# Single-pass bodies inside two-trip loops on three engines, and a finer last-batch split with the early sums moved to a transpose slot

A Trainium2 kernel in Tile, reviewed for correctness before it was run.

## The reference

~~~python
import numpy as np
def setup_inputs():
    B, N = 8, 2176
    return {
        "a": np.random.randn(B, N, N).astype(np.float32),
        "b": np.random.randn(B, N, N).astype(np.float32),
    }
def reference(a, b):
    prod = np.matmul(a, b)
    traces = np.diagonal(prod, axis1=1, axis2=2).sum(axis=-1)
    return traces.astype(np.float32)
import numpy as _np_drawn
_drawn = setup_inputs
def setup_inputs():
    _np_drawn.random.seed(228853995)
    return _drawn()
~~~

## The kernel before

This version passed the check below.

~~~python
from contextlib import ExitStack
import concourse.bass as bass
import concourse.tile as tile
from concourse import mybir
from concourse._compat import with_exitstack
class Counted:
    def __init__(self, nc, name):
        self.sem, self.count = nc.alloc_semaphore(name), 0
    def by(self, ins, n=1):
        ins.then_inc(self.sem, n)
        self.count += n
        return self.count
@with_exitstack
def tile_matmul_trace_kernel(
    ctx: ExitStack,
    tc: tile.TileContext,
    a: bass.AP,
    b: bass.AP,
    out: bass.AP,
):
    nc = tc.nc
    P = 128
    BATCH, N, N2 = a.shape
    assert N == N2 and N % P == 0
    NT = N // P
    SIX, FIVE = 6, 5
    TWICE = 2 * SIX
    assert TWICE + FIVE == NT
    LAST = BATCH - 1
    bf16 = mybir.dt.bfloat16
    f32 = mybir.dt.float32
    MUL, ADD = mybir.AluOpType.mult, mybir.AluOpType.add
    SLOTS = 3
    HALF = 8 * P
    const = ctx.enter_context(tc.tile_pool(name="const", bufs=1))
    big = ctx.enter_context(tc.tile_pool(name="big", bufs=1))
    psum = ctx.enter_context(tc.tile_pool(name="psum", bufs=1, space=bass.MemoryType.PSUM))
    at = big.tile([P, NT, N], bf16, tag="at")
    a_six = big.tile([P, TWICE, N], bf16, tag="a_six")
    b_six = big.tile([P, TWICE, N], bf16, tag="b_six")
    five = big.tile([P, FIVE, N], bf16, tag="five")
    identity32 = const.tile([P, P], f32, tag="identity32")
    identity16 = const.tile([P, P], bf16, tag="identity16")
    ones = const.tile([P, 1], f32, tag="ones")
    sums = const.tile([P, 2 * LAST], f32, tag="sums")
    late = const.tile([P, 8], f32, tag="late")
    diagonal = const.tile([P, P], bf16, tag="diagonal")
    result = const.tile([P, BATCH], f32, tag="result")
    slots = [psum.tile([P, 8, P], f32, tag=f"aT{k}", name=f"aT{k}") for k in range(SLOTS)]
    trace_ps = psum.tile([P, P], f32, tag="trace")
    total = psum.tile([1, 2 * LAST + 8], f32, tag="total")
    groups = [(0, SIX), (SIX * P, SIX), (TWICE * P, FIVE)]
    def tiles_of(rows, start, m):
        words = rows.bitcast(f32)
        dst = at[:, :, start:start + P * m].rearrange("q v (p r) -> q v p r", r=m)
        pairs, singles = [], []
        for first, bm in groups:
            v = first // P
            if bm % 2 == 0:
                for t in range(bm // 2):
                    pairs.append((v + 2 * t, first // 2 + t, bm // 2))
            else:
                singles += [(v + r, first + r, bm) for r in range(bm)]
        for v, c0, step in pairs:
            yield (
                [(f32, r, words[:, r, c0:c0 + step * (P - 1) + 1:step]) for r in range(m)],
                dst[:, v:v + 2, :, :],
                lambda ps: ps[:, 0:m, :].bitcast(bf16).rearrange("q r (p s) -> q s p r", s=2),
            )
        each = 16 // m
        for at0 in range(0, len(singles), each):
            some = singles[at0:at0 + each]
            yield (
                [
                    (bf16, n * m + r, rows[:, r, c0:c0 + step * (P - 1) + 1:step])
                    for n, (_, c0, step) in enumerate(some) for r in range(m)
                ],
                dst[:, some[0][0]:some[0][0] + len(some), :, :],
                lambda ps, k=len(some): ps.bitcast(bf16).rearrange("q a b -> q (a b)")[
                    :, 0:k * m * P
                ].rearrange("q (n r p) -> q n p r", r=m, p=P),
            )
    six_tiles = [
        t for g in range(2)
        for t in tiles_of(a_six[:, g * SIX:(g + 1) * SIX, :], g * SIX * P, SIX)
    ]
    five_tiles = list(tiles_of(five, TWICE * P, FIVE))
    tiles = five_tiles + six_tiles
    EACH, HEAD = len(tiles), len(five_tiles)
    SECOND = HEAD + len(six_tiles) // 2
    on_vector = [n for n in range(EACH) if n % 4 == 3]
    on_scalar = [n for n in range(EACH) if n % 4 != 3]
    def flat(t):
        return t.rearrange("p r k -> p (r k)")
    def six(src):
        return src[0:TWICE * P, :].rearrange("(g p r) k -> p g (r k)", g=2, r=SIX)
    def rows_of(src, start, m, r0, r1):
        return src[start:start + P * m, :].rearrange("(p r) k -> p (r k)", r=m)[:, r0 * N:r1 * N]
    by_twos = "p (g r) k -> p g (r k)"
    def last_b(v):
        if v < TWICE:
            return b_six[:, v, :]
        return five[:, v - TWICE, :]
    class Piece:
        def __init__(self, v0, v1, lo=0, hi=N, parts=((0, P),)):
            self.v0, self.v1, self.lo, self.hi, self.parts = v0, v1, lo, hi, parts
            t, base = (b_six, 0) if v0 < TWICE else (five, TWICE)
            start, m = next((s, m) for s, m in groups if s <= v0 * P < s + m * P)
            r0, r1 = v0 - start // P, v1 - start // P
            assert r1 <= m and (v1 - v0 == 1 or (lo, hi) == (0, N))
            self.dst = flat(t[:, v0 - base:v1 - base, :])[:, lo:hi + (v1 - v0 - 1) * N]
            src = b[LAST, start:start + P * m, :].rearrange("(p r) k -> p (r k)", r=m)
            self.src = src[:, r0 * N + lo:(r1 - 1) * N + hi]
    pieces = [
        Piece(0, 3), Piece(3, 6), Piece(6, 9), Piece(9, 12), Piece(12, 14),
        Piece(14, 15, parts=((0, 8), (8, 120), (120, P))), Piece(15, 16),
        Piece(16, 17, 4 * P, N), Piece(16, 17, P, 4 * P), Piece(16, 17, 0, P),
    ]
    shares = [
        (0, N, 0), (0, N, 0), (0, N, 0), (0, N, 0), (0, 0, 6), (0, N, 0), (HALF, N, 2),
        (4 * P, 8 * P, 0), (0, 0, 0), (0, 0, 0),
    ]
    words, middle = flat(b_six[:, 0:2, :].bitcast(f32)), N // 2
    nc.scalar.dma_start(out=words, in_=rows_of(a[0], TWICE * P, FIVE, 0, 1))
    nc.scalar.copy(out=five[:, 0, :middle], in_=words[:, :middle])
    nc.vector.tensor_copy(out=five[:, 0, middle:], in_=words[:, middle:])
    with tc.tile_critical(no_gpsimd_drain=True) as section:
        def counted(name):
            return Counted(nc, name)
        d_a6, d_a5, d_b6, d_b5 = (counted(f"load_{x}") for x in ("a6", "a5", "b6", "b5"))
        d_half = [counted(f"half{g}") for g in range(2)]
        d_late = [counted(f"late{n}") for n in range(len(pieces))]
        zeros, ready = counted("zeros"), counted("ready")
        moved, made = nc.alloc_semaphore("moved"), nc.alloc_semaphore("made")
        free = [nc.alloc_semaphore(f"free{k}") for k in range(SLOTS)]
        scalar_done, vector_done = counted("scalar_done"), counted("vector_done")
        product, early, added = counted("product"), counted("early"), counted("added")
        parts, summed, resulted = counted("parts"), counted("summed"), counted("resulted")
        stored, idle = counted("stored"), nc.alloc_semaphore("idle")
        gp = nc.gpsimd
        arrivals = []
        def fetch(count, dst, src, opens=0):
            reached = count.by(gp.dma_start(out=dst, in_=src), 16)
            if opens:
                arrivals.append((count.sem, reached, opens))
        for n in range(BATCH):
            if n == 0:
                fetch(d_a5, flat(five[:, 1:FIVE, :]), rows_of(a[0], TWICE * P, FIVE, 1, FIVE), 1)
            else:
                gp.wait_ge(product.sem, 2 * n - 1)
                fetch(d_a5, flat(five), rows_of(a[n], TWICE * P, FIVE, 0, FIVE), 1)
                gp.wait_ge(made, EACH * n)
            if n < LAST:
                fetch(d_a6, a_six.rearrange(by_twos, g=2), six(a[n]), 2)
            else:
                for g in range(2):
                    fetch(
                        d_half[g], flat(a_six[:, g * SIX:(g + 1) * SIX, :]),
                        rows_of(a[n], g * SIX * P, SIX, 0, SIX), 1,
                    )
            if n == 0:
                tc.wait_critical_data_deps()
                gp.wait_ge(zeros.sem, 2)
                for t in (identity32, identity16):
                    ready.by(gp.affine_select(
                        out=t, in_=t, compare_op=mybir.AluOpType.not_equal, fill=1.0, base=0,
                        pattern=[[-1, P]], channel_multiplier=1,
                    ))
            if n < LAST:
                gp.wait_ge(made, EACH * n + HEAD)
                fetch(d_b5, flat(five), rows_of(b[n], TWICE * P, FIVE, 0, FIVE))
                if n:
                    gp.wait_ge(product.sem, 2 * n)
                fetch(d_b6, b_six.rearrange(by_twos, g=2), six(b[n]))
                continue
            gp.wait_ge(product.sem, 2 * n)
            for k, piece in enumerate(pieces):
                if piece.v0 == TWICE:
                    gp.wait_ge(made, EACH * n + HEAD)
                for p0, p1 in piece.parts:
                    fetch(d_late[k], piece.dst[p0:p1], piece.src[p0:p1])
        for _ in range(20):
            gp.sem_inc(idle)
        gp.drain()
        sp = nc.sync
        for sem, reached, opens in arrivals:
            sp.wait_ge(sem, reached)
            sp.sem_inc(moved, opens)
        pe = nc.tensor
        pe.wait_ge(ready.sem, 3)
        for k in range(SLOTS):
            pe.sem_inc(free[k])
        with pe.Fori(0, BATCH):
            for n, (moves, _, _) in enumerate(tiles):
                if n in (0, HEAD, SECOND):
                    pe.wait_ge(moved, 1).then_inc(moved, -1)
                ps = slots[n % SLOTS]
                pe.wait_ge(free[n % SLOTS], 1).then_inc(free[n % SLOTS], -1)
                for dtype, place, src in moves:
                    if dtype == f32:
                        last = pe.transpose(ps[:, place, :], src, identity32)
                    else:
                        ps16 = ps.bitcast(bf16).rearrange("q a b -> q (a b)")
                        last = pe.transpose(ps16[:, place * P:(place + 1) * P], src, identity16)
                last.then_inc(made, 1)
        pe.wait_ge(product.sem, 2 * LAST)
        early.by(pe.matmul(total[:, 0:2 * LAST], ones, sums, start=True, stop=True))
        pe.wait_ge(scalar_done.sem, BATCH)
        pe.wait_ge(vector_done.sem, BATCH)
        work = []
        for k, (piece, (lo, hi, more)) in enumerate(zip(pieces, shares)):
            mine = []
            for v in range(piece.v0, piece.v1):
                row = last_b(v)
                for c in range(piece.lo, piece.hi, P):
                    if not lo <= c < hi:
                        mine.append((k, at[:, v, c:c + P], row[:, c:c + P]))
            work += mine
            if more:
                x = at[:, piece.v1 - 1, :]
                work += [(k, x[:, 0:P], x[:, 0:4 * P])] * more
        waited, real = -1, [w for w in work if w[2].shape[-1] == P]
        for w in work:
            k, x, y = w
            if k != waited:
                pe.wait_ge(d_late[k].sem, d_late[k].count)
                waited = k
            if y.shape[-1] == P:
                ins = pe.matmul(trace_ps, x, y, start=w is real[0], stop=w is real[-1])
            else:
                pe.matmul(slots[0][:, 0:4, :], x, y, start=True, stop=True)
        added.by(ins)
        act = nc.scalar
        for n in range(BATCH):
            for t in on_scalar:
                _, dst, view = tiles[t]
                if t == on_scalar[0] and n:
                    act.wait_ge(product.sem, 2 * n)
                act.wait_ge(made, EACH * n + t + 1)
                ins = act.copy(out=dst, in_=view(slots[t % SLOTS]))
                if t != on_scalar[-1]:
                    ins.then_inc(free[t % SLOTS], 1)
                else:
                    scalar_done.by(ins)
        dve = nc.vector
        ready.by(dve.memset(ones, 1.0))
        for t in (identity32, identity16):
            zeros.by(dve.memset(t, 0.0))
        def multiply_reduce(x, y, acc, out=None):
            return dve.tensor_tensor_reduce(
                out=x if out is None else out, in0=x, in1=y, scale=1.0, scalar=0.0,
                op0=MUL, op1=ADD, accum_out=acc,
            )
        for n in range(BATCH):
            for t in on_vector:
                _, dst, view = tiles[t]
                if t == on_vector[0] and n:
                    dve.wait_ge(product.sem, 2 * n)
                dve.wait_ge(made, EACH * n + t + 1)
                ins = dve.tensor_copy(out=dst, in_=view(slots[t % SLOTS]))
                if t != on_vector[-1]:
                    ins.then_inc(free[t % SLOTS], 1)
                else:
                    vector_done.by(ins)
            dve.wait_ge(vector_done.sem, n + 1).then_inc(free[on_vector[-1] % SLOTS], 1)
            dve.wait_ge(scalar_done.sem, n + 1).then_inc(free[on_scalar[-1] % SLOTS], 1)
            if n == LAST:
                continue
            for k, (load, t, v0) in enumerate(((d_b5, five, TWICE), (d_b6, b_six, 0))):
                dve.wait_ge(load.sem, 16 * (n + 1))
                product.by(multiply_reduce(
                    flat(at[:, v0:v0 + t.shape[1], :]), flat(t), sums[:, 2 * n + k:2 * n + k + 1],
                ))
        dve.wait_ge(early.sem, 1)
        dve.reduce_sum(
            out=result[:1, 0:LAST],
            in_=total[:, 0:2 * LAST].rearrange("o (b n) -> o b n", n=2),
            axis=mybir.AxisListType.X,
        )
        cols = 0
        for k, (piece, (lo, hi, _)) in enumerate(zip(pieces, shares)):
            if hi > lo:
                dve.wait_ge(d_late[k].sem, d_late[k].count)
                t, base = (b_six, 0) if piece.v0 < TWICE else (five, TWICE)
                if piece.v1 - piece.v0 > 1:
                    x = flat(at[:, piece.v0:piece.v1, :])
                    y = flat(t[:, piece.v0 - base:piece.v1 - base, :])
                else:
                    x, y = at[:, piece.v0, lo:hi], last_b(piece.v0)[:, lo:hi]
                parts.by(multiply_reduce(x, y, late[:, cols:cols + 1]))
                cols += 1
        dve.wait_ge(added.sem, 1)
        parts.by(multiply_reduce(identity32, trace_ps, late[:, cols:cols + 1], out=diagonal))
        cols += 1
        pe.wait_ge(parts.sem, cols)
        summed.by(pe.matmul(
            total[:, 2 * LAST:2 * LAST + cols], ones, late[:, :cols], start=True, stop=True,
        ))
        dve.wait_ge(summed.sem, 1)
        resulted.by(dve.reduce_sum(
            out=result[:1, LAST:], in_=total[:, 2 * LAST:2 * LAST + cols],
            axis=mybir.AxisListType.X,
        ))
        sp.wait_ge(resulted.sem, 1)
        stored.by(sp.dma_start(
            out=out.rearrange("(a b) -> a b", a=1), in_=result[:1, :],
        ), 16)
    landed = gp.to_reg(16)
    awaited = gp.wait_ge(stored.sem, landed).then_inc(stored.sem, 1)
    tc.add_manual_dep(
        awaited.ins, section.name,
        mybir.DependencyInfo(mybir.DependencyClass.NoSync, mybir.DependencyReason.DATA),
    )
_INS = ['a', 'b']
_OUTS = [((8,), 'float32')]
def kernel(**inputs):
    import numpy as _np
    import concourse.bacc as _bacc
    import concourse.tile as _tile
    from concourse import mybir as _mybir
    from concourse.bass_utils import run_bass_kernel_spmd as _run
    nc = _bacc.Bacc("TRN2", target_bir_lowering=False, num_devices=1)
    arrays, args = {}, []
    for name in _INS:
        a = _np.ascontiguousarray(inputs[name])
        if a.dtype.kind in "iu":
            a = a.astype(_np.int64)
        arrays[f"in_{name}_dram"] = a
        args.append(nc.dram_tensor(f"in_{name}_dram", a.shape, _mybir.dt.from_np(a.dtype), kind="ExternalInput").ap())
    for i, (shape, dtype) in enumerate(_OUTS):
        dt = _mybir.dt.from_np(_np.dtype(dtype))
        args.append(nc.dram_tensor(f"out_{i}_dram", shape, dt, kind="ExternalOutput").ap())
    with _tile.TileContext(nc) as tc:
        tile_matmul_trace_kernel(tc, *args)
    r = _run(nc, [arrays], core_ids=[0])
    got = tuple(r.results[0][f"out_{i}_dram"] for i in range(len(_OUTS)))
    return got[0]
~~~

## The change

The change reshapes the instruction streams of GpSimd, TensorE and VectorE. Each long body is put inside a `Fori(0, 2)` guarded by `If(turn)`, so one trip jumps over it and the other runs it; the twenty padding increments on `idle` are dropped. The last batch's loads of `b` become eleven pieces instead of ten, and most rows go to VectorE, leaving fewer TensorE matmuls for the last batch. The column sums for the first seven batches move behind that tail work into `early_ps`, a corner of `slots[1]`, and one fp32 matmul against `identity32` keeps TensorE busy between pieces.

~~~diff
--- before.py
+++ after.py
@@ -42,14 +42,15 @@
     identity32 = const.tile([P, P], f32, tag="identity32")
     identity16 = const.tile([P, P], bf16, tag="identity16")
     ones = const.tile([P, 1], f32, tag="ones")
     sums = const.tile([P, 2 * LAST], f32, tag="sums")
-    late = const.tile([P, 8], f32, tag="late")
+    late = const.tile([P, 10], f32, tag="late")
     diagonal = const.tile([P, P], bf16, tag="diagonal")
     result = const.tile([P, BATCH], f32, tag="result")
     slots = [psum.tile([P, 8, P], f32, tag=f"aT{k}", name=f"aT{k}") for k in range(SLOTS)]
     trace_ps = psum.tile([P, P], f32, tag="trace")
-    total = psum.tile([1, 2 * LAST + 8], f32, tag="total")
+    total = psum.tile([1, 10], f32, tag="total")
+    early_ps = slots[1][:1, 0, 0:2 * LAST]
     groups = [(0, SIX), (SIX * P, SIX), (TWICE * P, FIVE)]
     def tiles_of(rows, start, m):
         words = rows.bitcast(f32)
         dst = at[:, :, start:start + P * m].rearrange("q v (p r) -> q v p r", r=m)
@@ -111,16 +112,15 @@
             self.dst = flat(t[:, v0 - base:v1 - base, :])[:, lo:hi + (v1 - v0 - 1) * N]
             src = b[LAST, start:start + P * m, :].rearrange("(p r) k -> p (r k)", r=m)
             self.src = src[:, r0 * N + lo:(r1 - 1) * N + hi]
     pieces = [
-        Piece(0, 3), Piece(3, 6), Piece(6, 9), Piece(9, 12), Piece(12, 14),
-        Piece(14, 15, parts=((0, 8), (8, 120), (120, P))), Piece(15, 16),
+        Piece(0, 3), Piece(3, 6), Piece(6, 8), Piece(8, 10), Piece(10, 12), Piece(12, 14),
+        Piece(14, 15), Piece(15, 16),
         Piece(16, 17, 4 * P, N), Piece(16, 17, P, 4 * P), Piece(16, 17, 0, P),
     ]
-    shares = [
-        (0, N, 0), (0, N, 0), (0, N, 0), (0, N, 0), (0, 0, 6), (0, N, 0), (HALF, N, 2),
-        (4 * P, 8 * P, 0), (0, 0, 0), (0, 0, 0),
-    ]
+    all_rows = [(p.v0, p.v1, 0, N) for p in pieces]
+    shares = all_rows[:5] + [(12, 13, 0, N), all_rows[6], (15, 16, HALF, N), (16, 17, 4 * P, 8 * P), None, None]
+    WARM = 5
     words, middle = flat(b_six[:, 0:2, :].bitcast(f32)), N // 2
     nc.scalar.dma_start(out=words, in_=rows_of(a[0], TWICE * P, FIVE, 0, 1))
     nc.scalar.copy(out=five[:, 0, :middle], in_=words[:, :middle])
     nc.vector.tensor_copy(out=five[:, 0, middle:], in_=words[:, middle:])
@@ -135,63 +135,59 @@
         free = [nc.alloc_semaphore(f"free{k}") for k in range(SLOTS)]
         scalar_done, vector_done = counted("scalar_done"), counted("vector_done")
         product, early, added = counted("product"), counted("early"), counted("added")
         parts, summed, resulted = counted("parts"), counted("summed"), counted("resulted")
-        stored, idle = counted("stored"), nc.alloc_semaphore("idle")
+        stored = counted("stored")
         gp = nc.gpsimd
         arrivals = []
         def fetch(count, dst, src, opens=0):
             reached = count.by(gp.dma_start(out=dst, in_=src), 16)
             if opens:
                 arrivals.append((count.sem, reached, opens))
-        for n in range(BATCH):
-            if n == 0:
-                fetch(d_a5, flat(five[:, 1:FIVE, :]), rows_of(a[0], TWICE * P, FIVE, 1, FIVE), 1)
-            else:
-                gp.wait_ge(product.sem, 2 * n - 1)
-                fetch(d_a5, flat(five), rows_of(a[n], TWICE * P, FIVE, 0, FIVE), 1)
-                gp.wait_ge(made, EACH * n)
-            if n < LAST:
-                fetch(d_a6, a_six.rearrange(by_twos, g=2), six(a[n]), 2)
-            else:
-                for g in range(2):
-                    fetch(
-                        d_half[g], flat(a_six[:, g * SIX:(g + 1) * SIX, :]),
-                        rows_of(a[n], g * SIX * P, SIX, 0, SIX), 1,
-                    )
-            if n == 0:
-                tc.wait_critical_data_deps()
-                gp.wait_ge(zeros.sem, 2)
-                for t in (identity32, identity16):
-                    ready.by(gp.affine_select(
-                        out=t, in_=t, compare_op=mybir.AluOpType.not_equal, fill=1.0, base=0,
-                        pattern=[[-1, P]], channel_multiplier=1,
-                    ))
-            if n < LAST:
-                gp.wait_ge(made, EACH * n + HEAD)
-                fetch(d_b5, flat(five), rows_of(b[n], TWICE * P, FIVE, 0, FIVE))
-                if n:
-                    gp.wait_ge(product.sem, 2 * n)
-                fetch(d_b6, b_six.rearrange(by_twos, g=2), six(b[n]))
-                continue
-            gp.wait_ge(product.sem, 2 * n)
-            for k, piece in enumerate(pieces):
-                if piece.v0 == TWICE:
+        with gp.Fori(0, 2) as turn, gp.If(turn):
+            for n in range(BATCH):
+                if n == 0:
+                    fetch(d_a5, flat(five[:, 1:FIVE, :]), rows_of(a[0], TWICE * P, FIVE, 1, FIVE), 1)
+                else:
+                    gp.wait_ge(product.sem, 2 * n - 1)
+                    fetch(d_a5, flat(five), rows_of(a[n], TWICE * P, FIVE, 0, FIVE), 1)
+                    gp.wait_ge(made, EACH * n)
+                if n < LAST:
+                    fetch(d_a6, a_six.rearrange(by_twos, g=2), six(a[n]), 2)
+                else:
+                    for g in range(2):
+                        fetch(
+                            d_half[g], flat(a_six[:, g * SIX:(g + 1) * SIX, :]),
+                            rows_of(a[n], g * SIX * P, SIX, 0, SIX), 1,
+                        )
+                if n == 0:
+                    tc.wait_critical_data_deps()
+                    gp.wait_ge(zeros.sem, 2)
+                    for t in (identity32, identity16):
+                        ready.by(gp.affine_select(
+                            out=t, in_=t, compare_op=mybir.AluOpType.not_equal, fill=1.0, base=0,
+                            pattern=[[-1, P]], channel_multiplier=1,
+                        ))
+                if n < LAST:
                     gp.wait_ge(made, EACH * n + HEAD)
-                for p0, p1 in piece.parts:
-                    fetch(d_late[k], piece.dst[p0:p1], piece.src[p0:p1])
-        for _ in range(20):
-            gp.sem_inc(idle)
+                    fetch(d_b5, flat(five), rows_of(b[n], TWICE * P, FIVE, 0, FIVE))
+                    if n:
+                        gp.wait_ge(product.sem, 2 * n)
+                    fetch(d_b6, b_six.rearrange(by_twos, g=2), six(b[n]))
+                    continue
+                gp.wait_ge(product.sem, 2 * n)
+                for k, piece in enumerate(pieces):
+                    if piece.v0 == TWICE:
+                        gp.wait_ge(made, EACH * n + HEAD)
+                    for p0, p1 in piece.parts:
+                        fetch(d_late[k], piece.dst[p0:p1], piece.src[p0:p1])
         gp.drain()
         sp = nc.sync
         for sem, reached, opens in arrivals:
             sp.wait_ge(sem, reached)
             sp.sem_inc(moved, opens)
         pe = nc.tensor
-        pe.wait_ge(ready.sem, 3)
-        for k in range(SLOTS):
-            pe.sem_inc(free[k])
-        with pe.Fori(0, BATCH):
+        def transposes():
             for n, (moves, _, _) in enumerate(tiles):
                 if n in (0, HEAD, SECOND):
                     pe.wait_ge(moved, 1).then_inc(moved, -1)
                 ps = slots[n % SLOTS]
@@ -202,35 +198,36 @@
                     else:
                         ps16 = ps.bitcast(bf16).rearrange("q a b -> q (a b)")
                         last = pe.transpose(ps16[:, place * P:(place + 1) * P], src, identity16)
                 last.then_inc(made, 1)
-        pe.wait_ge(product.sem, 2 * LAST)
-        early.by(pe.matmul(total[:, 0:2 * LAST], ones, sums, start=True, stop=True))
+        with pe.Fori(0, 2) as turn:
+            with pe.If(turn):
+                pe.wait_ge(ready.sem, 3)
+                for k in range(SLOTS):
+                    pe.sem_inc(free[k])
+                with pe.Fori(0, BATCH):
+                    transposes()
         pe.wait_ge(scalar_done.sem, BATCH)
         pe.wait_ge(vector_done.sem, BATCH)
         work = []
-        for k, (piece, (lo, hi, more)) in enumerate(zip(pieces, shares)):
-            mine = []
+        for k, (piece, share) in enumerate(zip(pieces, shares)):
+            v0, v1, lo, hi = share or (0, 0, 0, 0)
             for v in range(piece.v0, piece.v1):
-                row = last_b(v)
                 for c in range(piece.lo, piece.hi, P):
-                    if not lo <= c < hi:
-                        mine.append((k, at[:, v, c:c + P], row[:, c:c + P]))
-            work += mine
-            if more:
-                x = at[:, piece.v1 - 1, :]
-                work += [(k, x[:, 0:P], x[:, 0:4 * P])] * more
-        waited, real = -1, [w for w in work if w[2].shape[-1] == P]
-        for w in work:
-            k, x, y = w
+                    if not (v0 <= v < v1 and lo <= c < hi):
+                        work.append((k, at[:, v, c:c + P], last_b(v)[:, c:c + P]))
+        waited = -1
+        for n, (k, x, y) in enumerate(work):
             if k != waited:
+                if waited == WARM:
+                    held = at[:, pieces[WARM].v1 - 1, 0:8 * P].bitcast(f32)
+                    pe.matmul(slots[0][:, 0:4, :], identity32, held, start=True, stop=True)
                 pe.wait_ge(d_late[k].sem, d_late[k].count)
                 waited = k
-            if y.shape[-1] == P:
-                ins = pe.matmul(trace_ps, x, y, start=w is real[0], stop=w is real[-1])
-            else:
-                pe.matmul(slots[0][:, 0:4, :], x, y, start=True, stop=True)
+            ins = pe.matmul(trace_ps, x, y, start=n == 0, stop=n == len(work) - 1)
         added.by(ins)
+        pe.wait_ge(product.sem, 2 * LAST)
+        early.by(pe.matmul(early_ps, ones, sums, start=True, stop=True))
         act = nc.scalar
         for n in range(BATCH):
             for t in on_scalar:
                 _, dst, view = tiles[t]
@@ -250,57 +247,56 @@
             return dve.tensor_tensor_reduce(
                 out=x if out is None else out, in0=x, in1=y, scale=1.0, scalar=0.0,
                 op0=MUL, op1=ADD, accum_out=acc,
             )
-        for n in range(BATCH):
-            for t in on_vector:
-                _, dst, view = tiles[t]
-                if t == on_vector[0] and n:
-                    dve.wait_ge(product.sem, 2 * n)
-                dve.wait_ge(made, EACH * n + t + 1)
-                ins = dve.tensor_copy(out=dst, in_=view(slots[t % SLOTS]))
-                if t != on_vector[-1]:
-                    ins.then_inc(free[t % SLOTS], 1)
+        with dve.Fori(0, 2) as turn, dve.If(turn):
+            for n in range(BATCH):
+                for t in on_vector:
+                    _, dst, view = tiles[t]
+                    if t == on_vector[0] and n:
+                        dve.wait_ge(product.sem, 2 * n)
+                    dve.wait_ge(made, EACH * n + t + 1)
+                    ins = dve.tensor_copy(out=dst, in_=view(slots[t % SLOTS]))
+                    if t != on_vector[-1]:
+                        ins.then_inc(free[t % SLOTS], 1)
+                    else:
+                        vector_done.by(ins)
+                dve.wait_ge(vector_done.sem, n + 1).then_inc(free[on_vector[-1] % SLOTS], 1)
+                dve.wait_ge(scalar_done.sem, n + 1).then_inc(free[on_scalar[-1] % SLOTS], 1)
+                if n == LAST:
+                    continue
+                for k, (load, t, v0) in enumerate(((d_b5, five, TWICE), (d_b6, b_six, 0))):
+                    dve.wait_ge(load.sem, 16 * (n + 1))
+                    product.by(multiply_reduce(
+                        flat(at[:, v0:v0 + t.shape[1], :]), flat(t), sums[:, 2 * n + k:2 * n + k + 1],
+                    ))
+        cols = 0
+        for k, share in enumerate(shares):
+            if share:
+                v0, v1, lo, hi = share
+                dve.wait_ge(d_late[k].sem, d_late[k].count)
+                t, base = (b_six, 0) if v0 < TWICE else (five, TWICE)
+                if v1 - v0 > 1:
+                    x = flat(at[:, v0:v1, :])
+                    y = flat(t[:, v0 - base:v1 - base, :])
                 else:
-                    vector_done.by(ins)
-            dve.wait_ge(vector_done.sem, n + 1).then_inc(free[on_vector[-1] % SLOTS], 1)
-            dve.wait_ge(scalar_done.sem, n + 1).then_inc(free[on_scalar[-1] % SLOTS], 1)
-            if n == LAST:
-                continue
-            for k, (load, t, v0) in enumerate(((d_b5, five, TWICE), (d_b6, b_six, 0))):
-                dve.wait_ge(load.sem, 16 * (n + 1))
-                product.by(multiply_reduce(
-                    flat(at[:, v0:v0 + t.shape[1], :]), flat(t), sums[:, 2 * n + k:2 * n + k + 1],
-                ))
-        dve.wait_ge(early.sem, 1)
-        dve.reduce_sum(
-            out=result[:1, 0:LAST],
-            in_=total[:, 0:2 * LAST].rearrange("o (b n) -> o b n", n=2),
-            axis=mybir.AxisListType.X,
-        )
-        cols = 0
-        for k, (piece, (lo, hi, _)) in enumerate(zip(pieces, shares)):
-            if hi > lo:
-                dve.wait_ge(d_late[k].sem, d_late[k].count)
-                t, base = (b_six, 0) if piece.v0 < TWICE else (five, TWICE)
-                if piece.v1 - piece.v0 > 1:
-                    x = flat(at[:, piece.v0:piece.v1, :])
-                    y = flat(t[:, piece.v0 - base:piece.v1 - base, :])
-                else:
-                    x, y = at[:, piece.v0, lo:hi], last_b(piece.v0)[:, lo:hi]
+                    x, y = at[:, v0, lo:hi], last_b(v0)[:, lo:hi]
                 parts.by(multiply_reduce(x, y, late[:, cols:cols + 1]))
                 cols += 1
         dve.wait_ge(added.sem, 1)
         parts.by(multiply_reduce(identity32, trace_ps, late[:, cols:cols + 1], out=diagonal))
         cols += 1
+        dve.wait_ge(early.sem, 1)
+        dve.reduce_sum(
+            out=result[:1, 0:LAST],
+            in_=early_ps.rearrange("o (b n) -> o b n", n=2),
+            axis=mybir.AxisListType.X,
+        )
         pe.wait_ge(parts.sem, cols)
-        summed.by(pe.matmul(
-            total[:, 2 * LAST:2 * LAST + cols], ones, late[:, :cols], start=True, stop=True,
-        ))
+        summed.by(pe.matmul(total[:, :cols], ones, late[:, :cols], start=True, stop=True))
         dve.wait_ge(summed.sem, 1)
         resulted.by(dve.reduce_sum(
-            out=result[:1, LAST:], in_=total[:, 2 * LAST:2 * LAST + cols],
-            axis=mybir.AxisListType.X,
+            out=result[:1, LAST:], in_=total[:, :cols], axis=mybir.AxisListType.X,
         ))
         sp.wait_ge(resulted.sem, 1)
         stored.by(sp.dma_start(
             out=out.rearrange("(a b) -> a b", a=1), in_=result[:1, :],
~~~

## The check

The check is the build for the chip, then a run in the instruction-level simulator with its race detector on. The run must end, and the outputs must be finite and agree with the reference within bounds. The ways it can end:

A. it passes
B. a data race: two accesses to the same memory (SBUF, PSUM or DRAM) that nothing orders
C. a semaphore race: a wait that different increments can meet, or an increment or clear that is not ordered with a wait and can change what the wait sees
D. deadlock or hang: instructions wait on each other for ever, whether the build finds the cycle, the simulator stops, or the run times out
E. NaN or inf turns up in an output or on the way
F. wrong values: finite, but they differ from the reference by more than the check allows
G. a read of memory that was never written or still holds another tile's data, or an access out of bounds
H. the build refuses the kernel: no space, an operand or instruction that the hardware rules do not allow, or a check of the builder such as low-precision accumulation
I. the chip stops the program with an error

## The review, before the run

**Two-trip loops.** `with gp.Fori(0, 2) as turn, gp.If(turn)` gives `turn` the values 0 and 1. The body runs once whichever way the condition is read, so the Python counts kept by `Counted.by` still equal the executed increments. In the PE stream, `pe.wait_ge(ready.sem, 3)`, the three `free` increments and the eight-trip loop all sit under the `If`. `ready` gets two increments from the selects and one from the `ones` memset. The memsets that GpSimd awaits come before VectorE's own loop, so no new cycle forms.

**Slot tokens.** There are 8 + 18 = 26 tiles per batch. The last tile in slot 0 is 24 (ScalarE, direct increment). In slot 1 it is 25 (through `scalar_done`), and in slot 2 it is 23 (through `vector_done`). Both forwarding waits remain inside the VectorE batch loop, before `if n == LAST`. The tokens balance as before.

**`early_ps` in `slots[1]`.** The last readers of that slot are ScalarE (tile 25) and VectorE (tile 19, ahead of 23). PE passes `pe.wait_ge(scalar_done.sem, BATCH)` and `pe.wait_ge(vector_done.sem, BATCH)` before any tail matmul, so the reads are over. No transpose writes the slot afterwards. VectorE reads it only after `dve.wait_ge(early.sem, 1)`. `sums` is complete because PE waits for `product` to reach 14. Moving that wait later is harmless: ScalarE's last batch itself starts behind `product` ≥ 14, so `scalar_done` = 8 implies it.

**PSUM.** Three slots of two banks, `trace` and `total` make eight banks. The skill page "PSUM — Partial Sum Buffer" says a starting matmul clears accumulate bits over its whole bank. The extra matmul starts in `slots[0]` and the early one in `slots[1]`, so neither disturbs the group open in `trace_ps`.

**Extra matmul.** `held` is `at[:, 13, 0:1024]` seen as 512 fp32 words, one bank of output. The byte offset is a multiple of four. In the last batch's products row 13 is never overwritten by VectorE, whose share of piece 5 is `(12, 13, 0, N)`. Each word takes its exponent from a finite bf16, so no NaN arises. The output is never read.

**Coverage of the last batch.** VectorE takes rows 0–11, row 12, row 14, row 15 from 1024 and row 16 from 512 to 1024. PE takes row 13 (17 blocks), row 15 below 1024 (8), row 16 from 1024 (9), then 3 and 1 blocks. Every column of all 17 rows is covered once. VectorE's in-place writes to `at` never touch a region PE reads.

**Counts.** Nine shares plus the diagonal give `cols` = 10. That matches `late`, `total` and the `parts` wait, with every column written. Each `d_late` reaches 16 and is awaited at its own count. Eleven late semaphores replace ten plus `idle`.

**Loads.** `b_six` is refilled after `product` ≥ 14. Piece 5 is the first into `five`, and `piece.v0 == TWICE` still makes GpSimd wait for `made` ≥ 190, when the A rows in `five` have been transposed. Later pieces follow in program order. All row ranges satisfy the assert in `Piece`.

**Tail order.** PE signals `added`, then `early`, then waits for `parts`. VectorE waits for `added`, writes the diagonal, waits for `early`, then `summed`. There is no cycle. The first reduction into `result` has no semaphore of its own, but a later VectorE instruction signals `resulted`, the same reliance as before.

**Space and numerics.** SBUF use is about 201 KB per partition, under the usable limit. Products still accumulate in fp32.

**Least trusted place.** `tc.wait_critical_data_deps()` is now emitted inside a nested GpSimd block, and `If` receives a bare loop value. If the builder accepts both, that wait executes once, before the selects that open `ready`, so it still gates PE. A refusal there is the likeliest failure.

A 76%, B 5%, C 3%, D 4%, E 1%, F 2%, G 2%, H 6%, I 1%.
Forecast: A

## The result

The version passed the check. It also gave the right result on a Trainium2 chip.

## Which parts matter

Each of these was run through the same check:

- the change without its part at lines 139 to 183 (from `stored, idle = counted("stored"), nc.alloc_semaphore("idle")`) of the kernel before: passed the check
- the change without its part at lines 206 to 233 (from `pe.wait_ge(product.sem, 2 * LAST)`) of the kernel before: was refused by the build ("IndexError: slice (Some(0), Some(14), None) for dimension 1 is out of range [0, 10] for [1, 10] /   line 329, in kernel: tile_matmul_trace_kernel(tc, *args) /   line 203, in tile_matmul_trace_kernel: early.by(pe.matmul(total[:, 0:2 * LAST], ones, sums, start=True, stop=True))")
- the change without its part at lines 254 to 302 (from `for n in range(BATCH):`) of the kernel before: was refused by the build ("IndexError: slice (Some(0), Some(14), None) for dimension 1 is out of range [0, 10] for [1, 10] /   line 331, in kernel: tile_matmul_trace_kernel(tc, *args) /   line 274, in tile_matmul_trace_kernel: in_=total[:, 0:2 * LAST].rearrange("o (b n) -> o b n", n=2),")

## Why

**One pass per guarded body.** `with gp.Fori(0, 2) as turn, gp.If(turn)` and its PE and VectorE counterparts take two trips, and the guard holds on one of them. The Python totals in `Counted.by` therefore still equal the increments executed. The build accepted the form and the run ended. With PE and VectorE changed, the version that keeps the old GpSimd stream also passed, so that loop is not needed for the right result. Had the three `pe.sem_inc(free[k])` stood inside the `Fori` but outside the `If`, each slot would hold two tokens, and a transpose could overwrite a slot still being read (not run).

**Slot tokens.** A batch has 8 + 18 = 26 tiles: nine in slot 0, nine in slot 1, eight in slot 2. Tile 24 returns slot 0 directly. Tiles 25 and 23 return slots 1 and 2 through the two VectorE waits ending in `.then_inc(free[...], 1)`. Those stand before `if n == LAST`, inside the once-run body, so every batch returns what it took.

**The moved early sums.** Before `early_ps` in `slots[1]` is written, PE has passed `pe.wait_ge(scalar_done.sem, BATCH)` and `pe.wait_ge(vector_done.sem, BATCH)`, which cover the last readers of that slot. VectorE reads it after `dve.wait_ge(early.sem, 1)`. `sums` is complete by `pe.wait_ge(product.sem, 2 * LAST)`, that is 14.

The new place also matters for a second reason. The diagonal raises `parts` to 10 before VectorE reduces `early_ps`. PE may thus pass `pe.wait_ge(parts.sem, cols)` and write `total` while that reduction still reads. These are different banks. Had the early sums stayed in `total` under this new order, a PE write and a VectorE read could meet in one bank. The Trainium skill's "PSUM — Partial Sum Buffer" describes that as a hardware error (not run here).

**The tail group.** The accumulation in `trace_ps` is open while the extra matmul starts in `slots[0]`. A start clears accumulate bits only in its own bank, so the partial sum survives. Placed in the bank of `trace_ps`, it would have reset the group (not run).

**In-place products.** `multiply_reduce` writes back over `x`. VectorE's last-batch shares are rows 0 to 12, row 14, row 15 from column 1024, and row 16 from 512 to 1024. PE reads row 13 (17 blocks), row 15 below 1024 (8), row 16 from 1024 (9), then 3 and 1. The two sets are disjoint and cover all 17 rows once. `held` uses `pieces[WARM].v1 - 1`, row 13. Using `v0` would have read row 12, which VectorE overwrites (not run).

**Columns.** Nine shares and the diagonal make `cols` = 10, equal to the new width of `late` and of `total`. With its old width of 8, `late` would have lacked the last two columns (not run).

**Refills.** Pieces 0 to 4 go to `b_six` after `product` ≥ 14. Piece 5 is the first into `five`, and `piece.v0 == TWICE` still makes GpSimd wait for `made` ≥ 7·26 + 8 = 190.

**What the runs do not settle.** The two builds refused with `IndexError` only show that the narrower `total` needs the early sums moved on both PE and VectorE. They do not test the loops on those engines, the finer split or the extra matmul separately. No run shows what any part does for speed.

## On a chip

Nothing printed above says whether the simulator checks for two engines meeting in one PSUM bank. Here PE may write `total` while VectorE reads `early_ps`; the code puts the two in different banks. The version gave the right result on a Trainium2 chip.

## The review in hindsight

The forecast was right. The deciding steps were the counts: 26 tiles with balanced slot tokens, ten columns, disjoint regions for PE and VectorE, and the two `BATCH` waits ahead of the tail's reuse of the transpose slots.

There is one real gap. "Tail order" says "There is no cycle" and asks nothing about overlap. `parts` reaches 10 at the diagonal, before the wait on `early` and the reduction of `early_ps`, so PE's last matmul can run beside that read. The accesses are safe because `early_ps` left `total`'s bank; the PSUM paragraph counted the banks and checked that the open group in `trace_ps` is undisturbed, but did not compare these two accesses. The order of `parts.by(...)` and `dve.reduce_sum` in the code shows it.

The place named as least trusted, `tc.wait_critical_data_deps()` inside the guarded block, was accepted by the build. The passing run with the old GpSimd stream shows that the kernel works with or without that nesting.

## What to carry to other kernels

When a signal is moved ahead of a PSUM read, list what the waiting engine may now do during that read and compare banks, not only addresses: the PSUM skill page makes the bank and quadrant the unit of collision. When straight code is wrapped in a guarded loop, count how often the guarded body runs and check that initial semaphore tokens are given exactly once, inside it or outside the whole loop. When a shared tile is narrowed, find every slice of it on every engine; two partial versions here were refused for one that remained.
